# A change to a kernel

A Trainium2 kernel in Tile. Each change is traced through the code before it is run; then its result is given, and at the end why.

## The inputs

From the reference program:

~~~python
D_MODEL = 1024
BATCH = 1
SEQ = 256
DEPTH = 2
D_POOL = D_MODEL // 2
POOL_WINDOWS = (2, 4, 8, 16)
N_POOL_GROUPS = len(POOL_WINDOWS)
POOL_GROUP = D_POOL // N_POOL_GROUPS
D_ATTN = D_MODEL // 2
HEAD_DIM = 64
N_HEADS = D_ATTN // HEAD_DIM
DILATED_PATTERNS = ((128, 1), (512, 4), (2048, 16))
Q_BLOCK = 128
D_IN = D_POOL + 3 * D_ATTN
D_FF = 2816
N_EXPERTS = 8
TOP_K = 2
D_FF_EXPERT = 3584
EPS = 1e-6
N_DENSE = (DEPTH + 1) // 2
N_MOE = DEPTH // 2
kernel_name = "hybrid_pool_dilated_attn_moe_block"
_drawn_inputs = setup_inputs
def setup_inputs(seed: int = 0) -> dict:
    key = jax.random.key(seed)
    ks = jax.random.split(key, 20)
    f32 = jnp.float32
    nrm = lambda k, shape, fan_in: jax.random.normal(k, shape, f32) * (fan_in ** -0.5)
    gain = lambda k, shape: 1.0 + 0.05 * jax.random.normal(k, shape, f32)
    return {
        "x": jax.random.normal(ks[0], (BATCH, SEQ, D_MODEL), f32),
        "norm_mix": gain(ks[1], (DEPTH, D_MODEL)),
        "w_in": nrm(ks[2], (DEPTH, D_MODEL, D_IN), D_MODEL),
        "w_pool": nrm(ks[3], (DEPTH, N_POOL_GROUPS, POOL_GROUP, POOL_GROUP), POOL_GROUP),
        "pool_scale": gain(ks[4], (DEPTH, D_POOL)),
        "attn_gain": gain(ks[5], (DEPTH, D_ATTN)),
        "w_out": nrm(ks[6], (DEPTH, D_MODEL, D_MODEL), D_MODEL),
        "norm_ffn": gain(ks[7], (DEPTH, D_MODEL)),
        "ffn_wg": nrm(ks[8], (N_DENSE, D_MODEL, D_FF), D_MODEL),
        "ffn_wu": nrm(ks[9], (N_DENSE, D_MODEL, D_FF), D_MODEL),
        "ffn_wd": nrm(ks[10], (N_DENSE, D_FF, D_MODEL), D_FF),
        "w_router": nrm(ks[11], (N_MOE, D_MODEL, N_EXPERTS), D_MODEL),
        "moe_wg": nrm(ks[12], (N_MOE, N_EXPERTS, D_MODEL, D_FF_EXPERT), D_MODEL),
        "moe_wu": nrm(ks[13], (N_MOE, N_EXPERTS, D_MODEL, D_FF_EXPERT), D_MODEL),
        "moe_wd": nrm(ks[14], (N_MOE, N_EXPERTS, D_FF_EXPERT, D_MODEL), D_FF_EXPERT),
        "final_norm": gain(ks[15], (D_MODEL,)),
    }
def setup_inputs(seed=0):
    import zlib
    import numpy as np
    out = dict(_drawn_inputs(seed))
    spreads = {}
    factors = {}
    for name, (base, spread) in spreads.items():
        noise = np.random.default_rng([zlib.crc32(name.encode()), seed]).standard_normal(out[name].shape)
        drawn = base * np.exp(spread * noise) if base else spread * noise
        out[name] = __import__('jax').numpy.asarray(drawn.astype(out[name].dtype))
    for name, factor in factors.items():
        out[name] = (out[name] * factor).astype(out[name].dtype)
    return out
~~~

## The kernel

This version passes the check below. Parts that the changes do not touch are left out, as marked.

~~~python
from contextlib import ExitStack
import numpy as np
import concourse.bass as bass
import concourse.tile as tile
from concourse import mybir
from concourse.bass import ds
from concourse._compat import with_exitstack
F32 = mybir.dt.float32
F32R = mybir.dt.float32r
BF16 = mybir.dt.bfloat16
I32 = mybir.dt.int32
AF = mybir.ActivationFunctionType
ALU = mybir.AluOpType
EngineType = mybir.EngineType
AX = mybir.AxisListType
P = 128
SEQ = 256
NT = 2
D = 1024
NK = 8
DEPTH = 2
NH = 8
HD = 64
NG = 4
D_FF = 2816
NFU = D_FF // 256
NE = 8
D_FFE = 3584
NC_E = D_FFE // 512
EPS = 1e-6
NEG = -1e30
PIECE = 2048
VROW = NH * 65 + 64
PAD = 16
HALF = PIECE // 2
RAW_BUFS = 9
MORE_BUFS = 3
SPLIT_BUFS = 4
LOOKAHEAD = 2
NO = NE - 1
NN = 3
HP = P // 2
WIDE_AHEAD = 3
G_MIX = 0
G_FFN = 16
G_POOL = 32
G_ATTN = 40
G_END = 48
C_ID = 0
C_GAIN = 128
C_CT = C_GAIN + G_END
C_BIAS = C_CT + 384
C_INV = C_BIAS + 384
C_TRI = C_INV + 64
C_TIE = C_TRI + 128
C_FIN = C_CT
C_IOTA = C_FIN + D
C_END = C_IOTA + 128
@with_exitstack
def hybrid_kernel(ctx: ExitStack, tc: tile.TileContext, x_d, cst_d, fin_d, router_d,
                  wpool_d, win_d, wout_d, ffn_d, moe_d, out_d):
    nc = tc.nc
    const = ctx.enter_context(tc.tile_pool(name="const", bufs=1))
    ring = ctx.enter_context(tc.tile_pool(name="ring", bufs=RAW_BUFS))
    small = ctx.enter_context(tc.tile_pool(name="small", bufs=2))
    work = ctx.enter_context(tc.tile_pool(name="work", bufs=2))
    ps = ctx.enter_context(tc.tile_pool(name="ps", bufs=2, space=bass.MemoryType.PSUM))
    xs = const.tile([P, NT, D], F32, name="xs")
    cst = const.tile([P, C_END], F32, name="cst")
    router = const.tile([P, NK, NE], F32, name="router")
    nc.scalar.dma_start(cst[:, 0:C_CT], cst_d[:, 0:C_CT])
    nc.sync.dma_start(xs[:, 0, :], x_d[0:P, :])
    gains = cst[:, C_GAIN:C_GAIN + G_END]
    ident = cst[:, C_ID:C_ID + P]
    junk = const.tile([P, 512], BF16, name="junk")
    half = const.tile([P, 1], F32, name="half")
# ... lines 77 to 80 left out
    def nm(s):
        uid[0] += 1
        return f"{s}_{uid[0]}"
    def bank(tag, bufs):
        return ps.tile([P, 512], F32, tag=tag, name=nm("ps" + tag), bufs=bufs)
    def bank_a():
        return bank("A", 4)
    def bank_s():
        return bank("S", 2)
    def bank_t():
        return bank("T", 2)
    more = []
    turn = [0]
    def raw_tile():
        i = turn[0]
        turn[0] += 1
        if more and i % (RAW_BUFS + MORE_BUFS) >= RAW_BUFS:
            return more[0].tile([P, PIECE], F32, tag="more", name=nm("raw"), bufs=MORE_BUFS)
        return ring.tile([P, PIECE], F32, tag="raw", name=nm("raw"), bufs=RAW_BUFS)
    class Split:
        def __init__(self, src, whole=True, dmas=1):
            self.raw = raw_tile()
            n = PIECE // dmas
            for i in range(dmas):
                nc.sync.dma_start(self.raw[:, i * n:(i + 1) * n], src[..., i * n:(i + 1) * n])
            self.parts = [None, None]
            if whole:
                for i in range(2):
                    self.part(i)
        def part(self, i):
            hi = ring.tile([P, HALF], F32R, tag="hi", name=nm("hi"), bufs=SPLIT_BUFS)
            lo = ring.tile([P, HALF], F32R, tag="lo", name=nm("lo"), bufs=SPLIT_BUFS)
            v = self.raw[:, i * HALF:(i + 1) * HALF]
            nc.scalar.activation(hi, v, AF.Copy)
            nc.vector.tensor_tensor(lo, v, hi.bitcast(F32), op=ALU.subtract)
            self.parts[i] = (hi, lo)
        def at(self, c0, n):
            i, c = divmod(c0, HALF)
            return tuple(v[:, c:c + n] for v in self.parts[i])
    stage = Split
    def mm3(out, x, w, first, last, x_moves=False):
        for i, (a, b) in enumerate(((x[0], w[0]), (x[1], w[0]), (x[0], w[1]))):
            lhs, rhs = (b, a) if x_moves else (a, b)
            nc.tensor.matmul(out, lhs, rhs, start=first and i == 0, stop=last and i == 2)
    def sumsq(ss, i, src, n):
        nc.scalar.activation(junk, src, AF.Square, scale=n ** -0.5, accum_out=ss[:, i:i + 1])
    def rstd_to(out, ss, parts):
        mean = small.tile([P, 1], F32, tag="mean", name=nm("mean"), bufs=4)
        if parts == 2:
            nc.vector.tensor_scalar(mean, ss[:, 0:1], ss[:, 1:2], EPS, op0=ALU.add, op1=ALU.add)
        else:
            nc.vector.tensor_scalar(mean, ss[:, 0:1], EPS, None, op0=ALU.add)
        nc.gpsimd.tensor_tensor(out, mean, half, op=ALU.pow)
    def new_ss():
        return small.tile([P, 2], F32, tag="ss", name=nm("ss"), bufs=4)
    def split_evac(*parts):
        for hi, lo, src, g in parts:
            if g is None:
                nc.scalar.activation(hi, src, AF.Copy)
            else:
                nc.scalar.activation(hi, src, AF.Copy, scale=g)
        for hi, lo, src, g in parts:
            if g is None:
                nc.vector.tensor_tensor(lo, src, hi.bitcast(F32), op=ALU.subtract)
            else:
                nc.vector.scalar_tensor_tensor(lo, src, g, hi.bitcast(F32), op0=ALU.mult, op1=ALU.subtract)
    def gain(base, k):
        return gains[:, base + k:base + k + 1]
    def turned(src, nk, hi, lo, k0, t, gbase):
        for kb in range(0, nk, 4):
            pt = bank_t()
            for k in range(4):
                nc.tensor.transpose(pt[:, k * P:(k + 1) * P], src[:, (kb + k) * P:(kb + k + 1) * P], ident)
            for k in range(4):
                split_evac((hi[:, k0 + kb + k, t * P:(t + 1) * P], lo[:, k0 + kb + k, t * P:(t + 1) * P],
                            pt[:, k * P:(k + 1) * P], gain(gbase, kb + k)))
    class Norm:
        def __init__(self):
            self.r = small.tile([P, NT], F32, tag="r", name=nm("r"), bufs=2)
        def of(self, t):
            return self.r[:, t:t + 1]
        def add(self, t, acc, prev):
            for nb in range(2):
                v = xs[:, t, nb * 512:(nb + 1) * 512]
                if prev is None:
                    nc.vector.tensor_tensor(v, v, acc[nb, t], op=ALU.add)
                else:
                    nc.vector.scalar_tensor_tensor(v, acc[nb, t], prev.of(t), v, op0=ALU.mult, op1=ALU.add)
        def stats(self, t):
            ss = new_ss()
            for nb in range(2):
                sumsq(ss, nb, xs[:, t, nb * 512:(nb + 1) * 512], D)
            rstd_to(self.of(t), ss, 2)
        def spread(self, pool):
            bank = bank_t()
            one = pool.tile([P, P], F32, tag="one", name=nm("one"), bufs=1)
            nc.gpsimd.memset(one, 1.0)
            for t in range(NT):
                diag = pool.tile([P, P], F32, tag="diag", name=nm("diag"), bufs=2)
                nc.vector.tensor_scalar(diag, ident, self.of(t), None, op0=ALU.mult)
                nc.tensor.matmul(bank[:, t * P:(t + 1) * P], one, diag, start=True, stop=True)
            bc = pool.tile([P, SEQ], F32, tag="rbc", name=nm("rbc"), bufs=1)
            nc.vector.tensor_copy(bc, bank[:, 0:SEQ])
            return bc.unsqueeze(1).to_broadcast([P, 2, SEQ])
    def tok(hi, lo, k, t):
        return hi[:, k, t * P:(t + 1) * P], lo[:, k, t * P:(t + 1) * P]
    def hpair(pool):
        return (pool.tile([P, NK, SEQ], F32R, tag="hh", name=nm("hh"), bufs=2),
                pool.tile([P, NK, SEQ], F32R, tag="hl", name=nm("hl"), bufs=2))
    def mixer(l, pool, norm, hh, hl, early=None):
        wpool = pool.tile([P, NG, P], F32, tag="wpool", name=nm("wpool"), bufs=1)
        va = pool.tile([P, NT, VROW], F32, tag="va", name=nm("va"), bufs=1)
        nc.gpsimd.memset(va, 1.0)
        up = pool.tile([P, NG, PAD + SEQ], F32, tag="up", name=nm("up"), bufs=1)
        nc.gpsimd.memset(up[:, :, 0:PAD], 0.0)
        qT = pool.tile([P, 4, SEQ], F32, tag="qT", name=nm("qT"), bufs=1)
        kT = pool.tile([P, 4, SEQ], F32, tag="kT", name=nm("kT"), bufs=1)
        def proj_t(piece, evac):
            w = stage(win_d[l, piece])
            pb = bank_a()
            for cb in range(2):
                for k in range(NK):
                    mm3(pb[:, cb * 256:(cb + 1) * 256], (hh[:, k, :], hl[:, k, :]), w.at(k * 256 + cb * P, P),
                        k == 0, k == NK - 1, x_moves=True)
            evac(pb.rearrange("p (c t) -> p c t", c=2))
        def scores(h):
# ... lines 207 to 213 left out
            m = small.tile([P, 2], F32, tag="m", name=nm("m"), bufs=4)
            nc.vector.tensor_reduce(m[:, 0:1], sb[:, 0:128], axis=AX.X, op=ALU.max)
            nc.vector.tensor_reduce(m[:, 1:2], sb[:, 128:384], axis=AX.X, op=ALU.max)
            nm_ = small.tile([P, 2], F32, tag="nm", name=nm("nm"), bufs=4)
            nc.vector.tensor_tensor(nm_, m, negr, op=ALU.mult)
            p = pool.tile([P, 512], F32, tag="p", name=nm("p"), bufs=4)
# ... lines 220 to 235 left out
        identb = pool.tile([P, P], BF16, tag="identb", name=nm("identb"), bufs=1)
        nc.vector.tensor_copy(identb, ident)
        biasb = pool.tile([P, 384], BF16, tag="biasb", name=nm("biasb"), bufs=1)
        nc.vector.tensor_copy(biasb, cst[:, C_BIAS:C_BIAS + 384])
        negr = small.tile([P, NT], F32, tag="negr", name=nm("negr"), bufs=2)
# ... lines 241 to 248 left out
        y = [pool.tile([P, D], F32, tag="xn", name=nm("y"), bufs=2) for t in range(NT)]
        for h in range(NH):
# ... lines 251 to 254 left out
            pm = pool.tile([P, 384], F32, tag="pm", name=nm("pm"), bufs=2)
# ... lines 256 to 260 left out
            rd = small.tile([P, 2], F32, tag="rd", name=nm("rd"), bufs=4)
# ... lines 262 to 268 left out
        def y_part(k0, t, src, gbase):
            part = y[t][:, k0 * P:k0 * P + 512]
            ss = new_ss()
            sumsq(ss, 0, src, 512)
            r = small.tile([P, 1], F32, tag="ry", name=nm("ry"), bufs=4)
            rstd_to(r, ss, 1)
            nc.vector.tensor_scalar(part, src, r, None, op0=ALU.mult)
            turned(part, 4, yh, yl, k0, t, gbase)
        for g2 in range(2):
# ... lines 278 to 280 left out
            for step in range(2 * g2 + 2):
# ... lines 282 to 284 left out
                nxt = pool.tile([P, 2, PAD + SEQ], F32, tag=f"win{step % 2}", name=nm("win"), bufs=1)
# ... lines 286 to 292 left out
                head = pool.tile([P, PAD], F32, tag="head", name=nm("head"), bufs=2)
# ... lines 294 to 301 left out
        def out_proj(kh, nb, t, w):
            for k in range(4):
                kk = 4 * kh + k
                mm3(acc[nb, t], tok(yh, yl, kk, t), w.at(k * 512, 512), kk == 4, kk == 3)
# ... lines 306 to 311 left out
        for nb in range(2):
# ... lines 313 to 317 left out
    def dense_ffn(l, i, pool, norm, hh, hl):
        acc = {(nb, t): bank_a() for t in range(NT) for nb in range(2)}
        def gated(a, ub):
            nc.vector.tensor_tensor(a, a, ub, op=ALU.mult)
            return a
        def a_tile(n):
            return work.tile([P, 512], F32, tag="a", name=nm("a"), bufs=2)[:, 0:n]
        def parted(a):
            ah = pool.tile([P, 512], F32R, tag="p", name=nm("ah"), bufs=4)
            al = pool.tile([P, 512], F32R, tag="p", name=nm("al"), bufs=4)
            split_evac((ah, al, a, None))
            return ah, al
# ... lines 330 to 360 left out
        def down_part(j, parts, w, t):
            for kk in range(2):
                c = kk * 256 + t * P
                for nb in range(2):
                    mm3(acc[nb, t], (parts[0][:, c:c + P], parts[1][:, c:c + P]), w.at(kk * D + nb * 512, 512),
                        j == 0 and kk == 0, j == NFU - 1 and kk == 1)
# ... lines 367 to 376 left out
        last = [(NFU - 2 + n, (prev, parts)[n], stage(ffn_d[i, NFU - 2 + n, 2])) for n in range(2)]
        return acc, lambda t: [down_part(j, p, w, t) for j, p, w in last]
    def handover(pool, gbase, acc=None, close=None, prev=None):
        norm = Norm()
        hh, hl = hpair(pool)
        for t in range(NT):
            if close is not None:
                close(t)
                norm.add(t, acc, prev)
            turned(xs[:, t, :], NK, hh, hl, 0, t, gbase)
            norm.stats(t)
        return norm, hh, hl
    def moe(l, pool, acc, close):
        hnh = pool.tile([P, NT, D], F32R, tag="hnh", name="hnh", bufs=1)
        hnl = pool.tile([P, NT, D], F32R, tag="hnl", name="hnl", bufs=1)
        logits = pool.tile([P, NT, NE], F32, tag="logits", name="logits", bufs=1)
        sel = pool.tile([P, NT, NE], BF16, tag="sel", name="sel", bufs=1)
        tie = cst[:, C_TIE:C_TIE + 64].rearrange("p (e j) -> p e j", j=NE)
        norm = Norm()
        grouter = pool.tile([P, NK, NE], F32, tag="grouter", name="grouter", bufs=1)
        nc.vector.tensor_tensor(grouter, router, gains[:, G_FFN + l * NK:G_FFN + (l + 1) * NK].unsqueeze(2)
                                .to_broadcast([P, NK, NE]), op=ALU.mult)
        trib = pool.tile([P, P], BF16, tag="trib", name="trib", bufs=1)
        nc.gpsimd.tensor_copy(trib, cst[:, C_TRI:C_TRI + P])
        oneb = pool.tile([P, P], BF16, tag="oneb", name="oneb", bufs=1)
        nc.gpsimd.memset(oneb, 1.0)
        def route(t):
            xn = xs[:, t, :]
            lb = bank_s()
            for kb in range(0, NK, 4):
                pt = bank_t()
                for k in range(4):
                    nc.tensor.transpose(pt[:, k * P:(k + 1) * P], xn[:, (kb + k) * P:(kb + k + 1) * P], ident)
                hk = work.tile([P, 512], F32, tag="a", name=nm("hk"), bufs=2)
                if kb:
                    nc.vector.tensor_copy(hk, pt)
                else:
                    nc.scalar.activation(hk, pt, AF.Copy)
                for k in range(4):
                    nc.tensor.matmul(lb[0:NE, 0:P], grouter[:, kb + k, :], hk[:, k * P:(k + 1) * P],
                                     start=kb + k == 0, stop=kb + k == NK - 1)
            norm.stats(t)
            lt = pool.tile([NE, P], F32, tag="lt", name=nm("lt"), bufs=2)
            nc.vector.tensor_copy(lt, lb[0:NE, 0:P])
            lb2 = bank_s()
            nc.tensor.transpose(lb2[:, 0:NE], lt, ident[0:NE, 0:NE])
            nc.vector.tensor_scalar(logits[:, t, :], lb2[:, 0:NE], norm.of(t), None, op0=ALU.mult)
            shape = [P, NE, NE]
            l_e = logits[:, t, :].unsqueeze(2).to_broadcast(shape)
            l_j = logits[:, t, :].unsqueeze(1).to_broadcast(shape)
            gt = pool.tile(shape, F32, tag="gt", name=nm("gt"), bufs=2)
            eq = pool.tile(shape, F32, tag="eq", name=nm("eq"), bufs=2)
            nc.vector.tensor_tensor(eq, l_j, l_e, op=ALU.is_equal)
            nc.vector.tensor_tensor(gt, l_j, l_e, op=ALU.is_gt)
            nc.vector.tensor_tensor(eq, eq, tie, op=ALU.mult)
            nc.vector.tensor_tensor(gt, gt, eq, op=ALU.add)
            rank = pool.tile([P, NE], F32, tag="rank", name=nm("rank"), bufs=2)
            nc.vector.tensor_reduce(rank, gt, axis=AX.X, op=ALU.add)
            nc.vector.tensor_scalar(sel[:, t, :], rank, 1.5, None, op0=ALU.is_lt)
            split_evac((hnh[:, t, :], hnl[:, t, :], xn, None))
        for t in range(NT):
            close(t)
            norm.add(t, acc, None)
            route(t)
        cb = bank_s()
        nc.tensor.matmul(cb[:, 0:8], trib, sel[:, 0, :], start=True, stop=True)
        nc.tensor.matmul(cb[:, 8:16], oneb, sel[:, 0, :], start=True, stop=False)
        nc.tensor.matmul(cb[:, 8:16], trib, sel[:, 1, :], start=False, stop=True)
        slot = pool.tile([P, NT, NE], F32, tag="slot", name="slot", bufs=1)
        nc.vector.tensor_tensor(slot, sel, cb[:, 0:16].rearrange("p (t e) -> p t e", e=NE), op=ALU.mult)
        class Group:
            def __init__(self, wide, narrow=None):
                self.wide, self.narrow = wide, narrow
                self.n = P if narrow is None else P + HP
                self.pm = pool.tile([P, NT, 2 * P], F32R, tag="pm", name=nm("pm"), bufs=2)
                self.rslot = pool.tile([P, 2], F32, tag="rslot", name=nm("rslot"), bufs=3)
                self.banks = {}
                wide.group, wide.col = self, 0
                wide.xg = [pool.tile([P, NK, P], F32R, tag=tag, name=nm(tag), bufs=2) for tag in ("xh", "xl")]
                if narrow is not None:
                    narrow.group, narrow.col = self, 1
                    narrow.xg = pool.tile([P, NK, HP], F32, tag="xs", name=nm("xn"), bufs=2)
            def mask(self, i):
                t, col = i % NT, i // NT
                if col == 0:
                    nc.vector.tensor_scalar(self.pm[:, t, 0:P], cst[:, C_IOTA:C_IOTA + P], self.wide.slot_col(t),
                                            None, op0=ALU.is_equal)
                elif self.narrow is not None:
                    nc.vector.tensor_scalar(self.pm[:, t, P:2 * P].rearrange("p (b s) -> p b s", b=2),
                                            cst[:, C_IOTA:C_IOTA + HP].unsqueeze(1).to_broadcast([P, 2, HP]),
                                            self.narrow.slot_col(t), None, op0=ALU.is_equal)
            def gather(self, j):
                bank = self.banks[j] = bank_t()
                for i in range(2):
                    k = 2 * j + i
                    n = 0
                    for part in (hnh, hnl):
                        for t in range(NT):
                            nc.tensor.matmul(bank[:, i * 256:i * 256 + self.n], part[:, t, k * P:(k + 1) * P],
                                             self.pm[:, t, 0:self.n], start=n == 0, stop=n == 3)
                            n += 1
            def evac(self, j):
                bank = self.banks.pop(j)
                parts = []
                for i in range(2):
                    k = 2 * j + i
                    g = gain(G_FFN + l * NK, k)
                    parts.append((self.wide.xg[0][:, k, :], self.wide.xg[1][:, k, :], bank[:, i * 256:i * 256 + P], g))
                    if self.narrow is not None:
                        nc.scalar.activation(self.narrow.xg[:, k, :], bank[:, i * 256 + P:i * 256 + P + HP], AF.Copy,
                                             scale=g)
                split_evac(*parts)
            def gather_scale(self):
                self.rb = bank_t()
                for col in range(1 if self.narrow is None else 2):
                    for t in range(NT):
                        nc.tensor.matmul(self.rb[:, col:col + 1], self.pm[:, t, col * P:(col + 1) * P].bitcast(F32),
                                         norm.of(t), start=t == 0, stop=t == NT - 1)
            def evac_scale(self):
                n = 1 if self.narrow is None else 2
                nc.vector.tensor_copy(self.rslot[:, 0:n], self.rb[:, 0:n])
        class Job:
            def __init__(self, src, slot_col, gate_col):
                self.src, self.slot_col, self.gate_col = src, slot_col, gate_col
                self.y = None
                self.banks = {}
            def scale(self):
                return self.group.rslot[:, self.col:self.col + 1]
            def turn_mask(self):
                self.tb = bank_t()
                for t in range(NT):
                    nc.tensor.transpose(self.tb[:, t * P:(t + 1) * P],
                                        self.group.pm[:, t, self.col * P:(self.col + 1) * P].bitcast(F32), ident)
            def evac_mask(self):
                self.pT = pool.tile([P, NT * P], F32R, tag=self.kind + "pT", name=nm("pT"), bufs=1)
                nc.scalar.activation(self.pT, self.tb[:, 0:NT * P], AF.Copy)
            def evac_y(self, nb):
                yh = pool.tile([P, 512], F32R, tag="ah", name=nm("yh"), bufs=2)
                yl = pool.tile([P, 512], F32R, tag="al", name=nm("yl"), bufs=2)
                split_evac((yh, yl, self.y[nb], None))
                self.yp[nb] = yh, yl
            def add(self, nb, t):
                xv = xs[:, t, nb * 512:(nb + 1) * 512]
                nc.vector.scalar_tensor_tensor(xv, self.banks.pop((nb, t)), self.gate_col(t), xv, op0=ALU.mult, op1=ALU.add)
        class Wide(Job):
            kind = "w"
            splits = True
            def start(self):
                self.y = [bank_s() for nb in range(2)]
                self.yp = {}
            def evac(self, nb):
                self.evac_y(nb)
            def scatter(self, nb, t):
                b = self.banks[nb, t] = bank_s()
                for i in range(2):
                    nc.tensor.matmul(b, self.pT[:, t * P:(t + 1) * P], self.yp[nb][i], start=i == 0, stop=i == 1)
        class Narrow(Job):
            kind = "n"
            splits = False
            def start(self):
                self.y = [bank_a()]
                self.yp = {}
            def evac(self, nb):
                if nb == 0:
                    self.evac_y(0)
            def scatter(self, nb, t):
                b = self.banks[nb, t] = bank_a()
                rows = slice(nb * HP, (nb + 1) * HP)
                for i in range(2):
                    nc.tensor.matmul(b, self.pT[rows, t * P:(t + 1) * P], self.yp[0][i][rows, :], start=i == 0, stop=i == 1)
        class Chunk:
            def __init__(self, job, c):
                self.job, self.c = job, c
                self.n = 512 if job.splits else 256
            def silu(self):
                self.a = work.tile([P, 512], F32, tag="a", name=nm("a"), bufs=2)[:, 0:self.n]
                nc.scalar.activation(self.a, self.g[:, 0:self.n], AF.Silu, scale=self.job.scale())
            def gate_up(self):
                nc.vector.tensor_tensor(self.a, self.a, self.u[:, 0:self.n], op=ALU.mult)
            def turn(self):
                self.tb = bank_t()
                for j in range(self.n // P):
                    nc.tensor.transpose(self.tb[:, j * P:(j + 1) * P], self.a[:, j * P:(j + 1) * P], ident)
            def evac(self):
                if self.job.splits:
                    self.ah = pool.tile([P, 512], F32R, tag="ah", name=nm("ah"), bufs=2)
                    self.al = pool.tile([P, 512], F32R, tag="al", name=nm("al"), bufs=2)
                    split_evac((self.ah, self.al, self.tb, None))
                else:
                    self.aT = pool.tile([P, 256], F32, tag="aT", name=nm("aT"), bufs=1)
                    nc.vector.tensor_copy(self.aT, self.tb[:, 0:256])
            def up(self, kind, h, w):
                if h == 0:
                    setattr(self, kind, bank_a())
                bank = getattr(self, kind)
                for i in range(2):
                    k = 2 * h + i
                    if self.job.splits:
                        mm3(bank, tuple(v[:, k, :] for v in self.job.xg), tuple(v[:, i * 512:(i + 1) * 512] for v in w),
                            k == 0, k == NK - 1)
                    else:
                        for half in range(2):
                            c = i * 512 + half * 256
                            nc.tensor.matmul(bank[half * HP:(half + 1) * HP, 0:256], self.job.xg[:, k, :], w[:, c:c + 256],
                                             start=k == 0, stop=k == NK - 1)
            def down(self, h, w):
# ... lines 583 to 596 left out
        def run(items, gathers):
# ... lines 598 to 606 left out
            before, after = {}, {}
            def at(s, f, *a):
                before.setdefault(s, []).append((f, a))
            def then(s, f, *a):
                after.setdefault(s, []).append((f, a))
            for n, ch in enumerate(chunks):
                b, nx, job = base[n], base[n + 1], ch.job
                final = n == len(chunks) - 1
                if ch.c == 3:
                    then(b + 1, job.turn_mask)
                    at(b + 2, job.evac_mask)
                at(b + 4, ch.silu)
                at(b + 8, ch.gate_up)
                if final:
                    then(b + 9, ch.turn)
                    at(b + 10, ch.evac)
                else:
                    then(nx + 3, ch.turn)
                    at(nx + 5, ch.evac)
                if ch.c == NC_E - 1 and not final:
                    e0 = base[n + 2]
                    for i in range(4):
                        nb, t = divmod(i, 2)
                        if t == 0:
                            at(e0 + 2 * nb, job.evac, nb)
                        then(e0 + 1 + i, job.scatter, nb, t)
                        at(e0 + 3 + i, job.add, nb, t)
                if (job, ch.c) in gathers:
                    make = gathers[job, ch.c]
                    made = []
                    for i in range(4):
                        at(b + i, lambda i=i, made=made, make=make: (made or made.append(make()), made[0].mask(i)))
                    for j in range(4):
                        then(b + 7 + j, lambda j=j, made=made: made[0].gather(j))
                        at(b + 8 + j, lambda j=j, made=made: made[0].evac(j))
                    then(b + 11, lambda made=made: made[0].gather_scale())
                    at(b + 12, lambda made=made: made[0].evac_scale())
            pieces = {}
            def fetch(s):
                kind, n, h = steps[s]
                if h % 2 == 0:
                    i = {"g": 0, "u": 2, "d": 4}[kind] + h // 2
                    pieces[s] = pieces[s + 1] = Split(chunks[n].job.src(chunks[n].c, i), whole=False)
                if chunks[n].job.splits:
                    pieces[s].part(h % 2)
            for s in range(LOOKAHEAD):
                fetch(s)
            for s in range(max(end, *before, *after) + 1):
# ... lines 655 to 658 left out
                if s < end:
                    kind, n, h = steps[s]
                    piece = pieces.pop(s)
                    if chunks[n].job.splits:
                        w = piece.parts[h % 2]
                    else:
                        w = piece.raw[:, h % 2 * HALF:(h % 2 + 1) * HALF]
                    if kind == "d":
                        chunks[n].down(h, w)
                    else:
                        chunks[n].up(kind, h, w)
                for f, a in after.get(s, ()):
                    f(*a)
            job = chunks[-1].job
            for nb in range(2):
                job.evac(nb)
            for t in range(NT):
                for nb in range(2):
                    job.scatter(nb, t)
                    job.add(nb, t)
                final_stats(t)
        first = Wide(lambda c, i: moe_d[0, c, i], lambda t: slot[:, t, 0:1], lambda t: gate[:, t, 0:1])
        g0 = Group(first)
        for i in range(NT):
            g0.mask(i)
        for j in range(NK // 2):
            g0.gather(j)
            g0.evac(j)
        g0.gather_scale()
        g0.evac_scale()
        nb_ = bank_t()
        for t in range(NT):
            nc.tensor.matmul(nb_[:, 0:NE], oneb, sel[:, t, :], start=t == 0, stop=t == NT - 1)
        counts = pool.tile([P, NE], F32, tag="counts", name="counts", bufs=1)
        nc.vector.tensor_copy(counts, nb_[:, 0:NE])
        shape7 = [P, NO, NO]
        c_e = counts[:, 1:NE].unsqueeze(2).to_broadcast(shape7)
        c_j = counts[:, 1:NE].unsqueeze(1).to_broadcast(shape7)
        less = pool.tile(shape7, F32, tag="less", name="less", bufs=1)
        same = pool.tile(shape7, F32, tag="same", name="same", bufs=1)
        nc.vector.tensor_tensor(less, c_j, c_e, op=ALU.is_lt)
        nc.vector.tensor_tensor(same, c_j, c_e, op=ALU.is_equal)
        nc.vector.tensor_tensor(same, same, tie[:, 1:NE, 1:NE], op=ALU.mult)
        nc.vector.tensor_tensor(less, less, same, op=ALU.add)
        order = pool.tile([P, NO], F32, tag="order", name="order", bufs=1)
        nc.vector.tensor_reduce(order, less, axis=AX.X, op=ALU.add)
        iota0 = pool.tile([P, NO], F32, tag="iota0", name="iota0", bufs=1)
        nc.vector.tensor_scalar(iota0, cst[:, C_IOTA:C_IOTA + NO], -1.0, None, op0=ALU.add)
        place = pool.tile(shape7, F32, tag="place", name="place", bufs=1)
        nc.vector.tensor_tensor(place, order.unsqueeze(1).to_broadcast(shape7), iota0.unsqueeze(2).to_broadcast(shape7),
                                op=ALU.is_equal)
        def placed(out, v):
            tmp = pool.tile(shape7, F32, tag="placed", name=nm("placed"), bufs=2)
            nc.vector.tensor_tensor(tmp, place, v.unsqueeze(1).to_broadcast(shape7), op=ALU.mult)
            nc.vector.tensor_reduce(out, tmp, axis=AX.X, op=ALU.add)
        which = pool.tile([P, NO], F32, tag="which", name="which", bufs=1)
        placed(which, cst[:, C_IOTA:C_IOTA + NO])
        which_i = pool.tile([P, NO], I32, tag="which_i", name="which_i", bufs=1)
        nc.vector.tensor_copy(which_i, which)
        slot_o = pool.tile([P, NT, NO], F32, tag="slot_o", name="slot_o", bufs=1)
        for t in range(NT):
            placed(slot_o[:, t, :], slot[:, t, 1:NE])
        gate = pool.tile([P, NT, NE], F32, tag="gate", name="gate", bufs=1)
        mx = pool.tile([P, NT], F32, tag="mx", name="mx", bufs=1)
        nc.vector.tensor_reduce(mx, logits, axis=AX.X, op=ALU.max)
        dif = pool.tile([P, NT, NE], F32, tag="dif", name="dif", bufs=1)
        nc.vector.tensor_tensor(dif, logits, mx.unsqueeze(2).to_broadcast([P, NT, NE]), op=ALU.subtract)
        nc.scalar.activation(dif, dif, AF.Exp)
        nc.vector.tensor_tensor(dif, dif, sel, op=ALU.mult)
        den = pool.tile([P, NT], F32, tag="den", name="den", bufs=1)
        nc.vector.tensor_reduce(den, dif, axis=AX.X, op=ALU.add)
        rden = pool.tile([P, NT], F32, tag="rden", name="rden", bufs=1)
        nc.vector.reciprocal(rden, den)
        nc.vector.tensor_tensor(rden, rden, norm.r, op=ALU.mult)
        nc.vector.tensor_tensor(gate, dif, rden.unsqueeze(2).to_broadcast([P, NT, NE]), op=ALU.mult)
        gate_o = pool.tile([P, NT, NO], F32, tag="gate_o", name="gate_o", bufs=1)
        for t in range(NT):
            placed(gate_o[:, t, :], gate[:, t, 1:NE])
        room = pool.tile([P, NE], F32, tag="room", name="room", bufs=1)
        nc.vector.memset(room[:, 0:1], float(P))
        nc.vector.tensor_scalar(room[:, 1:NE], order, NN - 0.5, float(HP - P), op0=ALU.is_lt, op1=ALU.mult)
        nc.vector.tensor_scalar(room[:, 1:NE], room[:, 1:NE], float(P), None, op0=ALU.add)
        for t in range(NT):
# ... lines 742 to 744 left out
        most = pool.tile([P, 1], F32, tag="most", name="most", bufs=1)
        nc.vector.tensor_reduce(most, counts, axis=AX.X, op=ALU.max)
        most_i = pool.tile([P, 1], I32, tag="most_i", name="most_i", bufs=1)
        nc.vector.tensor_copy(most_i, most)
        nc.gpsimd.dma_start(fin, fin_d.partition_broadcast(P))
        def ordered(kind, r):
            held = []
            def src(c, i):
                if not held:
                    held.append(nc.values_load(which_i[0:1, r:r + 1], engines=[EngineType.SP], min_val=1, max_val=NE - 1,
                                               skip_runtime_bounds_check_because="the place of one of seven experts"))
                return moe_d[ds(held[0], 1), c, i].rearrange("a p d -> p (a d)")
            return kind(src, lambda t: slot_o[:, t, r:r + 1], lambda t: gate_o[:, t, r:r + 1])
        narrow = [ordered(Narrow, r) for r in range(NN)]
        wide = [first] + [ordered(Wide, r) for r in range(NN, NO)]
        wc = [(job, c) for job in wide for c in range(NC_E)]
# ... lines 761 to 768 left out
        for m in range(2, len(wide)):
            gathers[wide[m - 1], 3] = lambda m=m: Group(wide[m], narrow[m - 1] if m <= NN else None)
        with tc.manual_schedule(engines={EngineType.PE, EngineType.DVE, EngineType.Activation}):
            run(items, gathers)
        n_most = nc.values_load(most_i[0:1, 0:1], min_val=0, max_val=SEQ,
                                skip_runtime_bounds_check_because="a count of the 256 tokens")
        with tc.If(n_most > 0):
            nc.vector.tensor_scalar(slot[:, :, 0], slot[:, :, 0], float(P), None, op0=ALU.subtract)
            with tc.For_i(0, NE) as e:
                cnt = small.tile([P, 1], I32, tag="cnt", name="cnt")
                nc.vector.tensor_copy(cnt, counts[:, ds(e, 1)])
                n_e = nc.values_load(cnt[0:1, 0:1], min_val=0, max_val=SEQ,
                                     skip_runtime_bounds_check_because="a count of the 256 tokens")
                with tc.If(n_e > 0):
                    sg_ = small.tile([P, 2, NT], F32, tag="slot_gate", name="slot_gate")
                    for t in range(NT):
                        nc.vector.tensor_copy(sg_[:, 0, t:t + 1], slot[:, t, ds(e, 1)])
                        nc.vector.tensor_copy(sg_[:, 1, t:t + 1], gate[:, t, ds(e, 1)])
                    job = Wide(lambda c, i: moe_d[ds(e, 1), c, i].rearrange("a p d -> p (a d)"),
                               lambda t: sg_[:, 0, t:t + 1], lambda t: sg_[:, 1, t:t + 1])
                    over = Group(job)
                    for i in range(NT):
                        over.mask(i)
                    for j in range(NK // 2):
                        over.gather(j)
                        over.evac(j)
                    over.gather_scale()
                    over.evac_scale()
                    run([(job, c) for c in range(NC_E)], {})
            for t in range(NT):
                final_stats(t)
    fin = cst[:, C_FIN:C_FIN + D]
    rfin = const.tile([P, NT], F32, name="rfin")
    def final_stats(t):
        ss = new_ss()
        for nb in range(2):
            sumsq(ss, nb, xs[:, t, nb * 512:(nb + 1) * 512], D)
        rstd_to(rfin[:, t:t + 1], ss, 2)
    with tc.tile_pool(name="dense", bufs=2) as pool:
        early = [stage(win_d[0, 0], dmas=2)]
        nc.sync.dma_start(xs[:, 1, :], x_d[P:SEQ, :])
        early.append(stage(win_d[0, 1], dmas=2))
        norm, *h = handover(pool, G_MIX)
        acc, close = mixer(0, pool, norm, *h, early)
        norm, *h = handover(pool, G_FFN, acc, close)
        acc, close = dense_ffn(0, 0, pool, norm, *h)
        norm, *h = handover(pool, G_MIX + NK, acc, close, norm)
        acc, close = mixer(1, pool, norm, *h)
    with tc.tile_pool(name="moe", bufs=2, reuse_waits="tile") as pool, \
            tc.tile_pool(name="more", bufs=MORE_BUFS, reuse_waits="tile") as extra:
        more.append(extra)
        moe(1, pool, acc, close)
    with tc.tile_pool(name="fin", bufs=4) as pool:
        for t in range(NT):
            for nb in range(2):
                cols = slice(nb * 512, (nb + 1) * 512)
                o = pool.tile([P, 512], F32, tag="o", name=nm("o"))
# ... lines 826 to 828 left out
def _constants():
    c = np.zeros((P, C_END), np.float32)
    i = np.arange(P)
    c[:, C_ID:C_ID + P] = np.eye(P)
    def mult(q, k):
        d = q - k
        n = (d <= 128).astype(np.int64) + (d % 4 == 0) + (d % 16 == 0)
        return np.where(d >= 0, n, 0)
# ... lines 837 to 847 left out
def _by_k(w, k0, nk, c0, ncol):
    return w[k0 * P:(k0 + nk) * P, c0:c0 + ncol].reshape(nk, P, ncol).transpose(1, 0, 2).reshape(P, nk * ncol)
# ... lines 850 to 870 left out
    moe = np.empty((NE, NC_E, 6, P, PIECE), np.float32)
# ... lines 872 to 890 left out
def kernel(**inputs):
# ... lines 892 to 895 left out
    for name, v in _layout(inputs).items():
        v = np.ascontiguousarray(v)
        arrays[f"in_{name}"] = v
        args.append(nc.dram_tensor(f"in_{name}", v.shape, mybir.dt.from_np(v.dtype), kind="ExternalInput").ap())
    args.append(nc.dram_tensor("out", (SEQ, D), F32, kind="ExternalOutput").ap())
# ... lines 901 to 905 left out
~~~

## The check

Each version is built for the chip and then run in the instruction-level simulator with its race detector on. The run must end, and the outputs must be finite and agree with the reference within bounds. A version can fail by a data race, a semaphore race, a deadlock, NaN or inf, wrong values, a read of memory that it has not written, or a refusal by the build. The simulator fills memory that was never written with NaN and refuses most reads of bytes that still belong to an earlier tile. Tile gives a tile its slot at its first write; tiles of one tag take their slots in the order in which the code first writes them, while other ready work may be reordered; a deadlock over slots is found when the kernel is built.

## Change 1, to the kernel above

~~~diff
--- before.py
+++ after.py
@@ -37,6 +37,7 @@
 MORE_BUFS = 3
 SPLIT_BUFS = 4
 LOOKAHEAD = 2
+WARM = 4, 5, 5
 NO = NE - 1
 NN = 3
 HP = P // 2
@@ -90,6 +91,7 @@
     def bank_t():
         return bank("T", 2)
     more = []
+    oneb = None
     turn = [0]
     def raw_tile():
         i = turn[0]
@@ -154,6 +156,9 @@
             for k in range(4):
                 split_evac((hi[:, k0 + kb + k, t * P:(t + 1) * P], lo[:, k0 + kb + k, t * P:(t + 1) * P],
                             pt[:, k * P:(k + 1) * P], gain(gbase, kb + k)))
+    def idle(bank, n):
+        for _ in range(n):
+            nc.tensor.matmul(bank[:, P:512], oneb, oneb.unsqueeze(1).to_broadcast([P, 3, P]), start=True, stop=True)
     class Norm:
         def __init__(self):
             self.r = small.tile([P, NT], F32, tag="r", name=nm("r"), bufs=2)
@@ -396,6 +401,7 @@
         grouter = pool.tile([P, NK, NE], F32, tag="grouter", name="grouter", bufs=1)
         nc.vector.tensor_tensor(grouter, router, gains[:, G_FFN + l * NK:G_FFN + (l + 1) * NK].unsqueeze(2)
                                 .to_broadcast([P, NK, NE]), op=ALU.mult)
+        nonlocal oneb
         trib = pool.tile([P, P], BF16, tag="trib", name="trib", bufs=1)
         nc.gpsimd.tensor_copy(trib, cst[:, C_TRI:C_TRI + P])
         oneb = pool.tile([P, P], BF16, tag="oneb", name="oneb", bufs=1)
@@ -413,14 +419,12 @@
                 else:
                     nc.scalar.activation(hk, pt, AF.Copy)
                 for k in range(4):
-                    nc.tensor.matmul(lb[0:NE, 0:P], grouter[:, kb + k, :], hk[:, k * P:(k + 1) * P],
+                    nc.tensor.matmul(lb[:, 0:NE], hk[:, k * P:(k + 1) * P], grouter[:, kb + k, :],
                                      start=kb + k == 0, stop=kb + k == NK - 1)
             norm.stats(t)
-            lt = pool.tile([NE, P], F32, tag="lt", name=nm("lt"), bufs=2)
-            nc.vector.tensor_copy(lt, lb[0:NE, 0:P])
-            lb2 = bank_s()
-            nc.tensor.transpose(lb2[:, 0:NE], lt, ident[0:NE, 0:NE])
-            nc.vector.tensor_scalar(logits[:, t, :], lb2[:, 0:NE], norm.of(t), None, op0=ALU.mult)
+            nc.vector.tensor_scalar(logits[:, t, :], lb[:, 0:NE], norm.of(t), None, op0=ALU.mult)
+            if t:
+                idle(lb, WARM[0])
             shape = [P, NE, NE]
             l_e = logits[:, t, :].unsqueeze(2).to_broadcast(shape)
             l_j = logits[:, t, :].unsqueeze(1).to_broadcast(shape)
@@ -433,15 +437,17 @@
             rank = pool.tile([P, NE], F32, tag="rank", name=nm("rank"), bufs=2)
             nc.vector.tensor_reduce(rank, gt, axis=AX.X, op=ALU.add)
             nc.vector.tensor_scalar(sel[:, t, :], rank, 1.5, None, op0=ALU.is_lt)
-            split_evac((hnh[:, t, :], hnl[:, t, :], xn, None))
+            split_evac((hnh[:, t, :], hnl[:, t, :], xn, norm.of(t)))
         for t in range(NT):
             close(t)
             norm.add(t, acc, None)
             route(t)
         cb = bank_s()
         nc.tensor.matmul(cb[:, 0:8], trib, sel[:, 0, :], start=True, stop=True)
+        idle(cb, WARM[1])
         nc.tensor.matmul(cb[:, 8:16], oneb, sel[:, 0, :], start=True, stop=False)
         nc.tensor.matmul(cb[:, 8:16], trib, sel[:, 1, :], start=False, stop=True)
+        idle(cb, WARM[2])
         slot = pool.tile([P, NT, NE], F32, tag="slot", name="slot", bufs=1)
         nc.vector.tensor_tensor(slot, sel, cb[:, 0:16].rearrange("p (t e) -> p t e", e=NE), op=ALU.mult)
         class Group:
@@ -449,7 +455,6 @@
                 self.wide, self.narrow = wide, narrow
                 self.n = P if narrow is None else P + HP
                 self.pm = pool.tile([P, NT, 2 * P], F32R, tag="pm", name=nm("pm"), bufs=2)
-                self.rslot = pool.tile([P, 2], F32, tag="rslot", name=nm("rslot"), bufs=3)
                 self.banks = {}
                 wide.group, wide.col = self, 0
                 wide.xg = [pool.tile([P, NK, P], F32R, tag=tag, name=nm(tag), bufs=2) for tag in ("xh", "xl")]
@@ -486,22 +491,11 @@
                         nc.scalar.activation(self.narrow.xg[:, k, :], bank[:, i * 256 + P:i * 256 + P + HP], AF.Copy,
                                              scale=g)
                 split_evac(*parts)
-            def gather_scale(self):
-                self.rb = bank_t()
-                for col in range(1 if self.narrow is None else 2):
-                    for t in range(NT):
-                        nc.tensor.matmul(self.rb[:, col:col + 1], self.pm[:, t, col * P:(col + 1) * P].bitcast(F32),
-                                         norm.of(t), start=t == 0, stop=t == NT - 1)
-            def evac_scale(self):
-                n = 1 if self.narrow is None else 2
-                nc.vector.tensor_copy(self.rslot[:, 0:n], self.rb[:, 0:n])
         class Job:
             def __init__(self, src, slot_col, gate_col):
                 self.src, self.slot_col, self.gate_col = src, slot_col, gate_col
                 self.y = None
                 self.banks = {}
-            def scale(self):
-                return self.group.rslot[:, self.col:self.col + 1]
             def turn_mask(self):
                 self.tb = bank_t()
                 for t in range(NT):
@@ -550,7 +544,7 @@
                 self.n = 512 if job.splits else 256
             def silu(self):
                 self.a = work.tile([P, 512], F32, tag="a", name=nm("a"), bufs=2)[:, 0:self.n]
-                nc.scalar.activation(self.a, self.g[:, 0:self.n], AF.Silu, scale=self.job.scale())
+                nc.scalar.activation(self.a, self.g[:, 0:self.n], AF.Silu)
             def gate_up(self):
                 nc.vector.tensor_tensor(self.a, self.a, self.u[:, 0:self.n], op=ALU.mult)
             def turn(self):
@@ -621,15 +615,20 @@
                     then(b + 9, ch.turn)
                     at(b + 10, ch.evac)
                 else:
-                    then(nx + 3, ch.turn)
+                    then(nx - 1 if n else nx + 3, ch.turn)
                     at(nx + 5, ch.evac)
                 if ch.c == NC_E - 1 and not final:
                     e0 = base[n + 2]
                     for i in range(4):
-                        nb, t = divmod(i, 2)
-                        if t == 0:
-                            at(e0 + 2 * nb, job.evac, nb)
-                        then(e0 + 1 + i, job.scatter, nb, t)
+                        if job.splits:
+                            nb, t = divmod(i, 2)
+                            s = e0 + 1 + i
+                        else:
+                            t, nb = divmod(i, 2)
+                            s = e0 + 2 + t
+                        if i % 2 == 0:
+                            at(e0 + i, job.evac, i // 2)
+                        then(s, job.scatter, nb, t)
                         at(e0 + 3 + i, job.add, nb, t)
                 if (job, ch.c) in gathers:
                     make = gathers[job, ch.c]
@@ -639,8 +638,6 @@
                     for j in range(4):
                         then(b + 7 + j, lambda j=j, made=made: made[0].gather(j))
                         at(b + 8 + j, lambda j=j, made=made: made[0].evac(j))
-                    then(b + 11, lambda made=made: made[0].gather_scale())
-                    at(b + 12, lambda made=made: made[0].evac_scale())
             pieces = {}
             def fetch(s):
                 kind, n, h = steps[s]
@@ -684,8 +681,6 @@
         for j in range(NK // 2):
             g0.gather(j)
             g0.evac(j)
-        g0.gather_scale()
-        g0.evac_scale()
         nb_ = bank_t()
         for t in range(NT):
             nc.tensor.matmul(nb_[:, 0:NE], oneb, sel[:, t, :], start=t == 0, stop=t == NT - 1)
@@ -729,7 +724,6 @@
         nc.vector.tensor_reduce(den, dif, axis=AX.X, op=ALU.add)
         rden = pool.tile([P, NT], F32, tag="rden", name="rden", bufs=1)
         nc.vector.reciprocal(rden, den)
-        nc.vector.tensor_tensor(rden, rden, norm.r, op=ALU.mult)
         nc.vector.tensor_tensor(gate, dif, rden.unsqueeze(2).to_broadcast([P, NT, NE]), op=ALU.mult)
         gate_o = pool.tile([P, NT, NO], F32, tag="gate_o", name="gate_o", bufs=1)
         for t in range(NT):
@@ -792,8 +786,6 @@
                     for j in range(NK // 2):
                         over.gather(j)
                         over.evac(j)
-                    over.gather_scale()
-                    over.evac_scale()
                     run([(job, c) for c in range(NC_E)], {})
             for t in range(NT):
                 final_stats(t)
~~~

### Trace

1. The diff, in order.
 - `WARM = 4, 5, 5` and `oneb = None` are new; `nonlocal oneb` in `moe` binds the outer name.
 - `idle(bank, n)` adds n bf16 matmuls into `bank[:, 128:512]`.
 - The router matmul swaps operands and writes `lb[:, 0:8]`. `lt`, the second S bank and its transpose go. `idle(lb, 4)` runs for t = 1.
 - `hnh`/`hnl` are evacuated with scale `norm.of(t)`.
 - `idle(cb, 5)` appears twice.
 - `rslot`, `gather_scale`, `evac_scale`, `scale()`, the Silu scale and the `norm.r` product in `rden` go.
 - `ch.turn` (tag T) moves from `nx + 3` to `nx - 1` for n > 0.
 - Narrow scatters (tag A) are issued in pairs.

2. Who writes `oneb` before `idle` reads it? `nonlocal oneb` precedes every use of the name in `moe`, and `oneb = None` is local to `hybrid_kernel`, so the declaration is valid. `oneb = pool.tile(...)` and `nc.gpsimd.memset(oneb, 1.0)` precede `def route`, and `idle` is called only afterwards. The closure sees the tile. The dependency on the memset is tracked by tile access.

3. Are the operands of `idle` legal? The stationary operand is [128,128] bf16. The moving operand is `[P, 3, P]`, 384 elements with step 0 in the middle. The output is 384 fp32 = 1536 bytes, from byte 512 to 2048 of one bank, so it ends exactly at the bank edge. Both inputs are bf16. The output pattern is 2-D while the moving one is 3-D; the counts agree (384). The Trainium skill does not say how a builder compares those shapes, so a small uncertainty remains.

4. Router product. `hk[:, k*P:(k+1)*P]` is [d, token], stationary with M = 128; `grouter[:, kb+k, :]` is [d, 8], moving with N = 8. lhsT.T @ rhs gives [token, expert] in `lb[:, 0:8]`. The sum runs over eight k, start at 0 and stop at 7. The transposes in between write `pt`, a T tile in another bank, so no start touches the bits of `lb`. The former result after its transpose was the same [token, expert] block. All 128 partitions are written before `tensor_scalar` reads them.

5. Can `idle(lb, 4)` collide with the DVE read of `lb`? It stands after `tensor_scalar(logits[:, t, :], lb[:, 0:NE], ...)`. Columns are disjoint but the bank is the same, and the PSUM page of the Trainium skill says such a pair collides by bank and quadrant, not by address. The code is scheduled here by Tile, whose tracker serializes same-bank pairs of two engines within a tensor. PE therefore waits for the read. Nobody reads columns 128:512.

6. Does `idle(cb, ...)` destroy a sum? `cb[:, 0:8]` is a finished one-matmul group; the first `idle` clears bits over the bank, not data, as the PSUM page states. Then `cb[:, 8:16]` opens with start=True, setting its bits, and the next matmul adds with start=False. No idle matmul lies between those two. The second idle comes after the sum. The `slot` multiply reads columns 0:16 with data intact, after every PE write to the bank.

7. Is the norm applied exactly once? Formerly raw x was gathered, r entered Silu through `rslot`, and the linear `up` factor r entered through `rden * norm.r`. Now `split_evac(..., norm.of(t))` makes hi = round(x·r) and lo = x·r − hi. The 0/1 mask gathers the normalised row, and `gain` is applied in `evac`. Gate and up both contain r; the gate weight no longer does. `logits` still carries r, so softmax is unchanged. `norm.stats(t)` writes `norm.of(t)` before the evacuation, and the overflow path uses the same `hnh`. `scale()` has no remaining printed user; `down` is left out.

8. Step numbering for `turn`. Lines defining `base` are left out; `silu` at b+4, `gate_up` at b+8 and the n = 0 exception fit base 0, 8, 20, 32 with eight up steps followed by four down steps of the preceding chunk. For n = 0: gate_up before step 8, turn after 11, evac before 13. For n = 1: b = 8, gate_up before 16, turn after 19, evac before 25. For a middle n: gate_up b+8, turn after b+11. The last: turn after b+9, after its gate_up at b+8. `self.a` is always final before it is turned, and `nx - 1` for n = 0 would be 7, which the conditional avoids.

9. Can tag T, two slots, deadlock under `manual_schedule`? In terms of a chunk base b: the preceding turn lives from after b-1 to before b+5. `turn_mask` lives from after b+1 to before b+2: two live. Gathers start after b+7 and each is evacuated before the next step: j = 3 is issued after b+10 and evacuated before b+11. The chunk's own turn comes after b+11. The maximum is two, and each release is earlier in program order. The final chunk's turn at b+9 follows the release at b+5. The removed `gather_scale` bank, after b+11, would have added one; it is gone.

10. Narrow scatter. i = 0..3 gives (t,nb) = (0,0),(0,1),(1,0),(1,1). Evac(0) is before e0; evac(1) before e0+2 is a no-op. Scatters (nb0,t0),(nb1,t0) are after e0+2; (nb0,t1),(nb1,t1) after e0+3. Adds precede e0+3, e0+4, e0+5, e0+6. Each add pops a key scattered earlier: (1,1) at e0+6. `self.pT` was made at that job's c = 3.

11. Tag A, four slots. The narrow `y` is released by evac before e0. g is allocated in step e0. After e0+2: g, 00, 10 = three. Before e0+3, add(0,0) frees one; after e0+3: g, 10, 01, 11 = four. Before e0+4, silu frees g and add(1,0) frees one, and only then does u take a slot: three. It fits exactly. Would strict rotation fail, since the fourth scatter would want g's slot? Slots come from a free pool, and a narrow `y` held across several chunks of g and u shows that order of release is not rotational. A second narrow `y` alive at e0 would make five; the item order is left out, and sequential narrow jobs do not give it, since chunk n+1's down begins only at e0+8.

12. Paired scatters use rows 0:64 and 64:128, which are different row tiles. Do they share a bank? Both tiles are live together, so their banks differ. A reused bank had a DVE add between its old write and the new one. Wide keeps evac e0, e0+2, scatter e0+1..e0+4, adds e0+3..e0+6, as before. For `ah`/`al` with two slots, narrow's pair is released after e0+3, before the chunk evac at e0+5.

13. Weighing. No fault is found. The riskiest access is the fourth A bank after e0+3, covered by `at(e0 + 3 + i, job.add, nb, t)` freeing bank (0,0) beforehand, with the unseen item order as residue. Second is the 3-D moving operand of `idle` against a 2-D output, of equal count. The forecast is a pass.

Verdict before the run: it passes the check (chance of passing: 82 in 100).

### Result

The version passed the check. It also gave the right result on a Trainium2 chip.

## Why change 1 passed

A near version deadlocked:

~~~text
DeadlockException: Deadlock detected!
Tile yh_1647_8433 (needed by I-8435, InstActivation from kernel.py::141) is waiting for a slot of tag 'ah' of pool 'moe' (bufs=2); all of that tag's slots are held by ah_1643_8420, yh_1640_8411.
Tile psS_1649_8441 (needed by I-8442, InstMatmult from kernel.py::526) is waiting for a slot of tag 'S' of pool 'ps' (bufs=2); all of that tag's slots are held by psS_1346_7120, psS_1645_8428.
[cut]
~~~

From that version to this one:

~~~diff
--- before.py
+++ after.py
@@ -616,6 +616,6 @@
                     at(b + 10, ch.evac)
                 else:
-                    then(nx - 1, ch.turn)
-                    at(nx + 1, ch.evac)
+                    then(nx - 1 if n else nx + 3, ch.turn)
+                    at(nx + 5, ch.evac)
                 if ch.c == NC_E - 1 and not final:
                     e0 = base[n + 2]
~~~

The easiest place to break was the two-slot tag `ah` while a wide job hands over. There `job.evac(0)` writes a `yh` before e0, `job.evac(1)` writes another before e0+2, and the scatters that read the first `yh` come after e0+1 and e0+2. The next wide chunk's `self.ah` uses the same tag and stays live until that chunk's `down`. With `at(nx + 5, ch.evac)` and nx = e0 it is written before e0+5, when both readers of the first `yh` stand earlier.

The near version had `at(nx + 1, ch.evac)`, so `ah` came between the two `yh`. The message shows this: `yh_1647_8433` waits on `ah_1643_8420` and `yh_1640_8411`. The second scatter of the first `yh` (I-8442) waits for an S bank. These are likely held by `y[1]`, which the blocked `evac(1)` must read, and by the first scatter, whose `add` before e0+3 sits behind `evac(1)` on the Vector engine. That closes the cycle.

The deciding rule, from the message and the code, is that a tag's next tile needs a slot whose last reader does not depend on that tile. The turn at `nx - 1` passes for n > 0; for n = 0 this version keeps `nx + 3`.

The trace in hindsight. The forecast was right, but the decisive count is missing. Step 12 says "narrow's pair is released after e0+3, before the chunk evac at e0+5" and counts only narrow. Wide holds two pairs, the first released after e0+2, and its two S slots are never counted. Step 13 names the fourth A bank as the riskiest instead.

Step 12 is false in "A reused bank had a DVE add". At e0+2 the free A banks were last read by `gate_up`, `silu` or the narrow `split_evac`; only bank (0,0), free before e0+3, had an add.

Steps 8 and 11 infer `base` and the item order from left-out lines. The pass settles those slot counts and the builder's acceptance of the `idle` shape in step 3. The chip run gave the right result.

To carry over. When a chunk's evacuation or turn moves in a hand-made schedule, list every writer of each tag it shares with the job handover (here `ah` and `al`), and of the handover's own S banks, in code order. Check that the slot each needs is freed by a reader that stands earlier and needs nothing later.
